# A change to a kernel

A Trainium2 kernel in Tile. Each change is traced through the code before it is run; then its result is given, and at the end why.

## The inputs

From the reference program:

~~~python
D_MODEL = 1024
BATCH = 1
SEQ = 256
DEPTH = 2
GRID_W = 64
CTX_LEN = 256
HEAD_DIM = 64
MIX_W = D_MODEL
Q_BLOCK = 128
ROPE_THETA = 10000.0
DIFF_HEADS = MIX_W // 2 // (2 * HEAD_DIM)
DIFF_QK = DIFF_HEADS * 2 * HEAD_DIM
DIFF_V = DIFF_HEADS * 2 * HEAD_DIM
GQA_HEADS = MIX_W // 2 // HEAD_DIM
GQA_KV_HEADS = max(1, GQA_HEADS // 4)
GQA_GROUP = GQA_HEADS // GQA_KV_HEADS
GQA_Q = GQA_HEADS * HEAD_DIM
GQA_KV_W = GQA_KV_HEADS * HEAD_DIM
AB_Q = DIFF_QK + GQA_Q
AB_KV = DIFF_QK + DIFF_V + 2 * GQA_KV_W
AB_OUT = DIFF_V + GQA_Q
WINDOW = 128
WIN_HEADS = MIX_W // 2 // HEAD_DIM
WIN_KV_HEADS = max(1, WIN_HEADS // 4)
WIN_GROUP = WIN_HEADS // WIN_KV_HEADS
WIN_Q = WIN_HEADS * HEAD_DIM
WIN_KV_W = WIN_KV_HEADS * HEAD_DIM
NA_HEADS = MIX_W // 2 // HEAD_DIM
NA_W = NA_HEADS * HEAD_DIM
NA_ROWS_MAX = 8
NA_COLS = 16
CD_Q = WIN_Q + NA_W
CD_KV = 2 * WIN_KV_W + 2 * NA_W
CD_OUT = WIN_Q + NA_W
N_GROUPS = 4
EXPERTS_PER_GROUP = 8
TOP_K_IN_GROUP = 2
MOE_BLOCK = 128
def setup_inputs(seed=0):
    out = dict(first_inputs(seed))
    for name, value in second_inputs(seed + 1).items():
        if name != "x":
            out[name + "_2"] = value
    return out
def setup_inputs(seed=0):
    import zlib
    import numpy as np
    out = dict(_drawn_inputs(seed))
    spreads = {}
    factors = {'mod_b': 5.454,
     'diff_lambda': 7.594,
     'diff_subln_g': 52.28,
     'gqa_qk_g': 63.425,
     'cd_w_out': 4.265,
     'win_sink': 40.815,
     'na_rpb': 51.881,
     'moe_b_group': 64.0,
     'moe_b_router': 54.472,
     'attn_sinks_2': 8.0}
    for name, (base, spread) in spreads.items():
        noise = np.random.default_rng([zlib.crc32(name.encode()), seed]).standard_normal(out[name].shape)
        drawn = base * np.exp(spread * noise) if base else spread * noise
        out[name] = jnp.asarray(drawn.astype(out[name].dtype))
    for name, factor in factors.items():
        out[name] = (out[name] * factor).astype(out[name].dtype)
    return out
~~~

## The kernel

This version passes the check below. Parts that the changes do not touch are left out, as marked.

~~~python
import math
from contextlib import ExitStack, contextmanager
import numpy as np
import concourse.bass as bass
import concourse.tile as tile
from concourse import mybir
F32 = mybir.dt.float32
F32R = mybir.dt.float32r
I32 = mybir.dt.int32
AF = mybir.ActivationFunctionType
ALU = mybir.AluOpType
AX = mybir.AxisListType
ENG = mybir.EngineType
PSUM = bass.MemoryType.PSUM
DRAM = bass.MemoryType.DRAM
P = 128
D = 1024
KT = 8
ALPHA = 4.0 ** 0.25
LN_EPS = 1e-5
RMS_EPS = 1e-6
# ... lines 22 to 27 stand in the diff
HEAD_PAIRS = [0, 4, 1, 5, 2, 6, 3, 7]
def _dense_layout():
    lay, n = {}, 0
    for name, count, half in (
        ("ab_in", 5, True), ("ab_out", 2, False), ("cd_in", 5, True), ("cd_out", 2, False),
        *((f"{s}{l}", c, h) for l in range(2) for s, c, h in (
            ("proj", 14, True), ("br_a", 1, False), ("br_b", 1, False), ("br_c", 1, False),
            ("out", 2, False), ("ffn", 11, False), ("down", 6, True))),
    ):
        lay[name] = (n, count, half)
        n += count
    return lay, n
DENSE, N_DENSE = _dense_layout()
C_IDENT, C_TRI, C_ONES, C_IOTA, C_ROPE, C_PIDX = 0, 128, 256, 384, 512, 768
C_PART, C_IOTAM = C_PIDX + 1, C_PIDX + 3
N_CONST = C_IOTAM + 2 * P
def _constants():
    c = np.zeros((P, N_CONST), np.float32)
    p = np.arange(P)
    c[:, C_IDENT:C_IDENT + P] = np.eye(P)
    c[:, C_TRI:C_TRI + P] = p[:, None] < p[None, :]
# ... lines 49 to 59 left out
    for tt in range(2):
# ... lines 61 to 68 left out
    m[0, :, 0:256] = np.where(dist >= 0, dist, BIG)
    m[0, :, 256:512] = np.where((dist >= 0) & (dist < 128), dist, BIG)
    for tt in range(2):
        dq = (tt * P + p)[:, None] - np.arange(256)[None, :]
        m[1, :, tt * 256:tt * 256 + 256] = np.where(np.abs(dq) <= 128, 0.0, -BIG)
# ... lines 74 to 78 left out
class Builder:
    def __init__(self, ctx, tc, io, stop=None):
        self.tc, self.nc, self.io, self.stop = tc, tc.nc, io, stop
        nc = self.nc
        pool = lambda **k: ctx.enter_context(tc.tile_pool(**k))
        self.cpool = pool(name="const", bufs=1)
# ... lines 85 to 91 left out
    def constants(self):
        nc = self.nc
        c = self.cpool.tile([P, N_CONST], F32, name="cst")
        nc.scalar.dma_start(c, self.io["cst"])
        self.cst = c
        self.ident = c[:, C_IDENT:C_IDENT + P]
        self.tri = c[:, C_TRI:C_TRI + P]
        self.ones = c[:, C_ONES:C_ONES + P]
        self.iota = c[:, C_IOTA:C_IOTA + P]
        self.pidx = c[:, C_PIDX:C_PIDX + 1]
        self.brow = self.cpool.tile([P, N_BROW], F32, name="brow")
        nc.scalar.dma_start(self.brow, self.io["brow"].partition_broadcast(P))
        self.lncols = self.cpool.tile([P, 16, KT], F32, name="lncols")
        nc.scalar.dma_start(self.lncols, self.io["lncols"])
        self.mhalf = self.cpool.tile([P, 16], F32, name="mhalf")
        nc.vector.memset(self.mhalf, -0.5)
    def wpiece(self, src):
        pool = self.wpool
        if self.wextra is not None and self.wcount % (WRING + self.wextra[1]) >= WRING:
# ... lines 111 to 115 left out
    def dense(self, name, i, hs):
# ... lines 117 to 119 left out
        for a in range(1 if half and i == count - 1 else 2):
            w = self.wpiece(self.io["wd"][n0 + i][:, 2048 * a:2048 * a + 2048])
            for b in range(2):
# ... lines 123 to 127 left out
                parts.append((h, lo))
# ... lines 129 to 148 left out
    def bankB(self):
        return self.bank(self.side if self.lane else "B")
# ... lines 151 to 163 left out
    def to_hilo(self, src, n, xh, xl, k0, tok, scale=None, cols=None, pool=None):
# ... lines 165 to 167 left out
        for g in range(0, n, 4):
            m = min(4, n - g)
            b = self.bankB().rearrange("p (k t) -> p k t", k=4)
            for k in range(m):
                nc.tensor.transpose(b[:, k], src[g + k], self.ident)
            h = xh[:, k0 + g:k0 + g + m, tok:tok + P]
            lo = xl[:, k0 + g:k0 + g + m, tok:tok + P]
            if cols is not None:
# ... lines 176 to 183 left out
            if scale is None:
# ... lines 185 to 190 left out
    def silu_c(self, pool):
        nc = self.nc
        cc = pool.tile([P, KT * 32], F32, name="cc")
        nc.scalar.dma_start(cc, self.io["cc"])
        th = pool.tile([P, KT * 32], F32, name="cth")
        nc.scalar.activation(th, cc, AF.Tanh, scale=0.5)
        sc = self.cpool.tile([P, KT, 32], F32, name="sc")
# ... lines 198 to 207 left out
    def mods(self, l, g, pool, ev):
# ... lines 209 to 211 left out
        nc.scalar.dma_start(mb, self.io["modb"][l, g])
        for i in range(4):
            if i:
                yield
            for kk in range(2):
                k = 2 * i + kk
                w = self.wpiece(self.io["wmod"][l, g, i][:, kk * 2048:kk * 2048 + 2048])
# ... lines 219 to 223 left out
        if g == 0:
            b = self.bankB().rearrange("p (c s) -> p c s", c=4)
            for c in range(4):
                nc.tensor.transpose(b[:, c], row[:, c * P:c * P + P], self.ident)
            v = b.rearrange("p c (j r) -> p j c r", j=4)
            for r in range(2):
                sc = self.cpool.tile([P, KT], F32, name=f"scol{l}{r}")
                sh = self.cpool.tile([P, KT], F32, name=f"hcol{l}{r}")
# ... lines 232 to 238 left out
                self.cols[l].append((sc, sh))
        elif g == 1:
            self.sh2 = self.cpool.tile([64, 512], F32, tag="sh2", name="sh2")
# ... lines 242 to 244 left out
        else:
            nc.vector.tensor_scalar(row[0:64], row[0:64], 1.0, None, ALU.add)
            gb = []
            for i in range(2):
                t = ev.tile([P, 512], F32, tag="ev", name="gb")[0:64]
                nc.scalar.dma_start(t, self.io["lnp"][l, i])
                nc.vector.tensor_tensor(t, row[0:64], t, ALU.mult)
                gb.append(t)
# ... lines 253 to 277 left out
    def rope(self, src, dst, tt, heads, pool):
# ... lines 279 to 281 left out
        cos = self.cst[:, o:o + 64].unsqueeze(1).to_broadcast([P, heads, 64])
# ... lines 283 to 286 left out
        for half in range(2):
            sn = self.cst[:, o + 64 + 32 * half:o + 96 + 32 * half].unsqueeze(1).to_broadcast([P, heads, 32])
# ... lines 289 to 291 left out
    def rms_heads(self, src, dst, heads, grow, pool):
# ... lines 293 to 298 left out
        nc.vector.tensor_reduce(ss, sq, AX.X, ALU.add)
        r = self.rsqrt(ss, 1.0 / 64, RMS_EPS, heads)
        d3 = dst.rearrange("p (h d) -> p h d", d=64)
        nc.vector.tensor_tensor(d3, s3, r.unsqueeze(2).to_broadcast([P, heads, 64]), ALU.mult)
        nc.vector.tensor_tensor(d3, d3, grow.unsqueeze(1).to_broadcast([P, heads, 64]), ALU.mult)
    def transpose_out(self, src, n, dst, scale=None):
        nc = self.nc
        b = self.bankB().rearrange("p (k t) -> p k t", k=4)
        for k in range(n):
            nc.tensor.transpose(b[:, k], src[:, k * P:k * P + P], self.ident)
        if scale is None:
# ... lines 310 to 312 left out
    def scores(self, q, k, n):
        s = []
        for i in range(2):
# ... lines 316 to 318 left out
            s.append(b)
        return s
    def softmax_pair(self, s, n, pool, sink=None):
        nc = self.nc
        mx = self.sm(2)
        for i in range(2):
            nc.vector.reduce_max(mx[:, i:i + 1], s[i][:, :n], axis=AX.X)
        if sink is not None:
# ... lines 327 to 331 left out
        for i in range(2):
            p = pool.tile([P, 512], F32, tag="p", name="p")
            nc.scalar.activation(p[:, :n], s[i][:, :n], AF.Exp, bias=nm[:, i:i + 1], accum_out=ss[:, i:i + 1])
            ps.append(p)
        if sink is not None:
# ... lines 337 to 344 left out
    def pt(self, p, n, pool, eng=0):
        nc = self.nc
        b = self.bankB().rearrange("p (k t) -> p k t", k=4)
        m = n // P
        for k in range(m):
            nc.tensor.transpose(b[:, k], p[:, k * P:k * P + P], self.ident)
# ... lines 351 to 356 left out
    def pipeline(self, units):
        last = None
        for front, back in units:
            r = front()
            if last:
                last()
            last = lambda back=back, r=r: back(*r)
        last()
# ... lines 365 to 367 left out
    def heads_out(self, out, ob, rs):
        self.nc.vector.tensor_tensor(
            out.rearrange("p c (h d) -> p c h d", h=2), ob.rearrange("p (c h d) -> p c h d", c=4, h=2),
            rs.rearrange("p (c h) -> p c h", c=4).unsqueeze(3).to_broadcast([P, 4, 2, 64]), ALU.mult)
    def project(self, sl, xh, xl, tts, cols, evac, tick=False):
        for tt in tts:
# ... lines 374 to 381 left out
    def lam(self, pool):
# ... lines 383 to 386 left out
        s = self.cpool.tile([P, 2], F32, name="lams")
        nc.vector.tensor_reduce(s, pr, AX.X, ALU.add)
        e = self.cpool.tile([P, 2], F32, name="lame")
        nc.scalar.activation(e, s, AF.Exp)
        nl = self.cpool.tile([P, 1], F32, name="nlam")
# ... lines 392 to 394 left out
        sg = self.cpool.tile([P, P], F32, name="sublng")
        nc.vector.tensor_scalar(sg, self.brow[:, B_SUBLN:B_SUBLN + P], 1.0 - _lambda_init(0), None, ALU.mult)
        self.sublng = sg
    def layer0_attention(self, ctx):
        tc, nc, io = self.tc, self.nc, self.io
# ... lines 400 to 404 left out
        with tc.tile_pool(name="xin", bufs=1) as xp:
# ... lines 406 to 409 left out
            for _ in range(4):
# ... lines 411 to 413 left out
            for tt in range(4):
                if tt == 1:
                    w0 = self.dense("ab_in", 0, hp)
                with tc.issue_after(self.wlast):
                    nc.sync.dma_start(xin[tt], io["x" if tt < 2 else "ctx"][(tt % 2) * P:(tt % 2) * P + P])
                self.to_hilo(xin[tt], KT, xh, xl, 0, tt * P, cols=self.cols[0][tt // 2], pool=ev)
        with ExitStack() as c2:
# ... lines 421 to 447 left out
            def kvg_evac(tt, acc):
# ... lines 449 to 455 left out
                self.transpose_out(t, 1, kg[:, tt * P:tt * P + P].unsqueeze(1))
            def keys(tt):
                return (0, 512) if tt < 2 else (256, 256)
            def diff(tt):
# ... lines 460 to 467 left out
                def back(h, ps, ss):
                    if h == 0:
                        st["ob"] = self.bankB()
# ... lines 471 to 482 left out
                    nc.vector.tensor_tensor(o3, b3, rs.unsqueeze(2).to_broadcast([P, 4, P]), ALU.mult)
# ... lines 484 to 486 left out
                    nc.vector.tensor_reduce(sv, sq, AX.X, ALU.add)
                    r = self.rsqrt(sv, 1.0 / P, RMS_EPS, 4)
                    nc.vector.tensor_tensor(o3, o3, r.unsqueeze(2).to_broadcast([P, 4, P]), ALU.mult)
                    nc.vector.tensor_tensor(o3, o3, self.sublng.unsqueeze(1).to_broadcast([P, 4, P]), ALU.mult)
                return [(lambda h=h: front(h), lambda *r, h=h: back(h, *r)) for h in range(4)]
            def gqa(tt):
# ... lines 493 to 497 left out
                def back(i, ps, ss):
                    if i == 0:
                        st["ob"], st["rs"] = self.bankB(), self.sm(8)
# ... lines 501 to 528 left out
    def out_and_norm(self, l, name, hp, xh, xl, ev, tts, ctx, route):
        tc, nc, io = self.tc, self.nc, self.io
# ... lines 531 to 534 left out
        def residual(i):
            def f(tt, acc):
                t = ev.tile([P, 512], F32, tag="ev", name="t")
                c = slice(i * 512, i * 512 + 512)
                hs = self.h(tt)[:, c]
                nc.vector.tensor_tensor(t, acc, rows[tt // 2][0][:, c], ALU.mult)
                nc.vector.scalar_tensor_tensor(hs, hs, ALPHA, t, ALU.mult, ALU.add)
                if i == 1:
                    finish(tt)
            return f
        def finish(tt):
            h = self.h(tt)
            self.normalize(h)
            f = tp.tile([P, D], F32, tag="f", name="f")
            nc.vector.tensor_tensor(f, h, rows[tt // 2][1], ALU.mult)
            nc.vector.tensor_tensor(f, f, rows[tt // 2][2], ALU.add)
            nc.gpsimd.dma_start(self.fbuf[tt * P:tt * P + P], f)
            route(tt, f)
        for i in range(2):
            self.project(self.dense(name, i, hp), xh, xl, tts, 512, residual(i))
    def gather(self, src, tab, c, dst):
# ... lines 556 to 561 stand in the diff
        fbuf, logits = self.fbuf, self.logits
        ybuf = self.dram.tile([2 * T, D], F32, name=f"ybuf{l}")
        def mt(shape, name, dt=F32):
# ... lines 565 to 570 stand in the diff
            nc.gpsimd.memset(xg, 0.0)
        L = logits
        g = L[:, :, 0:4]
        gmax = mt([P, nt], "gmax")
        nc.vector.tensor_reduce(gmax, g, AX.X, ALU.max)
        sub = mt([P, nt, 4], "gsub")
        gb = gmax.unsqueeze(2).to_broadcast([P, nt, 4])
        nc.vector.tensor_tensor(sub, g, gb, ALU.subtract)
        nc.scalar.activation(sub, sub, AF.Exp)
        gs = mt([P, nt], "gs")
        nc.vector.tensor_reduce(gs, sub, AX.X, ALU.add)
# ... lines 582 to 599 stand in the diff
            nc.vector.tensor_tensor(sel[:, t].rearrange("p e g -> p g e"),
                                    L[:, t, 4:36].rearrange("p (g e) -> p g e", g=4),
                                    ohg[:, t].unsqueeze(2).to_broadcast([P, 4, 8]), ALU.mult)
        ein = mt([P, nt, 8], "ein")
        nc.vector.tensor_reduce(ein, sel, AX.X, ALU.add)
        oh1, v1 = first_hot(ein, 8, "f1")
        ein2 = mt([P, nt, 8], "ein2")
        nc.vector.scalar_tensor_tensor(ein2, oh1, -BIG, ein, ALU.mult, ALU.add)
        oh2, v2 = first_hot(ein2, 8, "f2")
        E = [mt([P, nt, NE], f"E{a}") for a in range(2)]
        for a, oh in enumerate((oh1, oh2)):
            for t in range(nt):
                nc.vector.tensor_tensor(E[a][:, t].rearrange("p (g e) -> p g e", g=4),
                                        ohg[:, t].unsqueeze(2).to_broadcast([P, 4, 8]),
                                        oh[:, t].unsqueeze(1).to_broadcast([P, 4, 8]), ALU.mult)
        EE = mt([P, nt, NE], "EE")
        nc.vector.tensor_tensor(EE, E[0], E[1], ALU.add)
        EC = mt([P, nt, NE], "EC")
# ... lines 618 to 653 stand in the diff
        nc.tensor.matmul(mb[0:NE, 0:NE], lhsT=eix, rhs=uh, start=True, stop=True)
        mb2 = self.bankB()
        nc.tensor.matmul(mb2[0:NE, 0:NE], lhsT=cnt, rhs=uh, start=True, stop=True)
        meta = keep([1, 2 * NE], "meta", I32)
        nc.vector.tensor_copy(meta[:, 0:NE], mb[0:1, 0:NE])
        nc.vector.tensor_copy(meta[:, NE:2 * NE], mb2[0:1, 0:NE])
        ubase = mt([P, NE], "ubase")
        nc.vector.tensor_scalar(ubase, urow, float(T), None, ALU.mult)
        rank = self.bankB()[:, 0:nt * NE].rearrange("p (t e) -> p t e", t=nt)
        nc.tensor.matmul(rank, lhsT=self.tri, rhs=EE, start=True, stop=False)
        nc.tensor.matmul(rank, lhsT=self.ones, rhs=EC, start=False, stop=True)
        pos = mt([P, 2, nt], "pos")
        pm = mt([P, nt, NE], "pm")
        nc.vector.tensor_tensor(pm, rank, ubase.unsqueeze(1).to_broadcast([P, nt, NE]), ALU.add)
        tmp = mt([P, nt, NE], "ptmp")
        for a in range(2):
            nc.vector.tensor_tensor(tmp, E[a], pm, ALU.mult)
            nc.vector.tensor_reduce(pos[:, a], tmp, AX.X, ALU.add)
        posi = mt([P, 2, nt], "posi", I32)
        nc.vector.tensor_copy(posi, pos)
        phi, plo = [], []
        for name, c, op, out in (("hi", 7, ALU.logical_shift_right, phi), ("lo", 127, ALU.bitwise_and, plo)):
            i = mt([P, 2, nt], f"{name}i", I32)
            nc.vector.tensor_scalar(i, posi, c, None, op)
            f = mt([P, 2, nt], f"{name}f")
            nc.vector.tensor_copy(f, i)
            out.append(f)
        phi, plo = phi[0], plo[0]
        def rows_of(src):
            x = mt([P, GC], "sx")
            nc.vector.tensor_scalar(x, src, 0.0, float(1 << 16), ALU.is_equal, ALU.mult)
            nc.vector.tensor_tensor(x, x, src, ALU.add)
            return x
        GC = NE * nt
        tb, sb, qb = (self.bankB()[:, 0:GC] for _ in range(3))
        obs = {}
        for out, parts in ((tb, self.iota[:, 0:P]), (sb, self.cst[:, C_IOTAM:C_IOTAM + P]),
                           (qb, self.cst[:, C_IOTAM + P:C_IOTAM + 2 * P])):
            for t in range(nt):
                for a in range(2):
                    if out is tb:
                        tok = self.sm(1)
                        nc.vector.tensor_scalar(tok, self.pidx, float(a * T + t * P + 1), None, ALU.add)
                        obs[t, a] = mt([P, GC], f"ob{t}{a}_", F32R)
                        nc.vector.tensor_scalar(obs[t, a], self.iota[:, 0:GC], phi[:, a, t:t + 1], tok,
                                                ALU.is_equal, ALU.mult)
                    oa = rp.tile([P, P], F32R, tag="oa", name="oa", bufs=2)
                    nc.vector.tensor_scalar(oa, parts, plo[:, a, t:t + 1], None, ALU.is_equal)
                    nc.tensor.matmul(out, lhsT=oa, rhs=obs[t, a],
                                     start=t == 0 and a == 0, stop=t == nt - 1 and a == 1)
            if out is tb:
                tx = rows_of(tb)
                gx = mt([P, GC], "gx")
                nc.vector.tensor_scalar(gx, tb, float(T), float(T), ALU.is_gt, ALU.mult)
                gtab = keep([P, GC], "gtab", I32)
                nc.vector.scalar_tensor_tensor(gtab, tx, -1.0, gx, ALU.add, ALU.subtract)
                meta2 = keep([1, 2 * NE], "meta2", I32)
                nc.vector.scalar_tensor_tensor(meta2, gtab[0:1, 0:2 * NE], 0.0, meta, ALU.mult, ALU.add)
        def gather(c, xg):
            return self.gather(fbuf, gtab, c, xg)
        for u in range(AHEAD):
            self.gathered = gather(u * nt, XG[u]).ins
        stabs = [keep([P, GC], "stab", I32)]
        nc.vector.tensor_scalar(stabs[0], tx, -1.0, None, ALU.add)
        for i, b in enumerate((sb, qb)):
            sx = rows_of(b)
            nc.vector.tensor_scalar(sx, sx, -1.0, float(2 << i), ALU.add, ALU.mult)
            stabs.append(keep([P, GC], f"stab{i}", I32))
            nc.vector.tensor_scalar(stabs[-1], sx, self.cst[:, C_PART + i:C_PART + i + 1], None, ALU.add)
        e2 = mt([P, nt], "e2")
        nc.vector.tensor_tensor(e2, v2, v1, ALU.subtract)
        nc.scalar.activation(e2, e2, AF.Exp)
        den = mt([P, nt], "den")
# ... lines 727 to 731 left out
        return meta, meta2, gtab, stabs, rw, XG, ybuf
    def expert_weights(self, src):
        return [[self.wpiece(src(i, slice(2048 * a, 2048 * a + 2048))) for a in range(2)] for i in range(3)]
    def experts(self, l, nt, mp, first, meta, meta2, gtab, stabs, XG, ybuf):
        tc, nc = self.tc, self.nc
        T = nt * P
        AHEAD = len(XG)
        wm = self.io["wmoe"][l]
        def gather(c, xg):
            self.gather(self.fbuf, gtab, c, xg)
        def rows_T(xg, xT):
            for i in range(2):
                xb = self.bankB().rearrange("p (k t) -> p k t", k=4)
                for k in range(4):
                    nc.tensor.transpose(xb[:, k], xg[:, (4 * i + k) * P:(4 * i + k + 1) * P], self.ident)
                nc.vector.tensor_copy(xT[:, 4 * i:4 * i + 4], xb)
        def scatter(parts, c, ys):
            nc.gpsimd.indirect_dma_start(
                out=ybuf.rearrange("r (m d) -> (r m) d", m=1 << parts),
                out_offset=bass.IndirectOffsetOnAxis(ap=stabs[parts][:, c:c + 1], axis=0), in_=ys, in_offset=None,
                bounds_check=(2 * T << parts) - 1, oob_is_err=False)
        def w2slice(W, k, a, n):
            return W[2][k // 2][:, k % 2 * D + a:k % 2 * D + a + n]
        def wslice(W, m, k, f):
            return W[m][k // 4][:, k % 4 * 512 + f * 256:k % 4 * 512 + f * 256 + 256]
        def quarter(c, W, xT, between):
            hb = self.bankB()[:, 0:128].rearrange("p (k t) -> p k t", k=2)
            hT = mp.tile([P, 4, P], F32, tag="hT", name="hT", bufs=2)[:, 0:2, 0:64]
            acc = self.bankA()[:, 0:256]
            for k in range(KT):
                for m in range(2):
                    for f in range(2):
                        r = 64 * m + 32 * f
                        nc.tensor.matmul(acc[r:r + 32], lhsT=xT[:, k, 0:32], rhs=wslice(W, m, k, f),
# ... lines 766 to 770 left out
            for i in range(2):
                nc.tensor.transpose(hb[:, i], s[:, i * P:i * P + P], self.ident[0:64, 0:64])
            nc.vector.tensor_copy(hT, hb)
            yb = self.bankA()[:, 0:256]
            for k in range(4):
                for m in range(4):
                    nc.tensor.matmul(yb[32 * m:32 * m + 32], lhsT=hT[:, k % 2, 32 * (k // 2):32 * (k // 2) + 32],
                                     rhs=w2slice(W, k, 256 * m, 256), start=k == 0, stop=k == 3)
# ... lines 779 to 781 left out
        def half(c, W, xT, between):
            hb = self.bankB()[:, 0:256].rearrange("p (k t) -> p k t", k=4)
            hT = mp.tile([P, 4, P], F32, tag="hT", name="hT", bufs=2)
            for f in range(2):
                acc = self.bankA()[:, 0:256]
                for k in range(KT):
                    for m in range(2):
                        nc.tensor.matmul(acc[64 * m:64 * m + 64], lhsT=xT[:, k, 0:64], rhs=wslice(W, m, k, f),
# ... lines 790 to 795 left out
                for i in range(2):
                    nc.tensor.transpose(hb[:, 2 * f + i], s[:, i * P:i * P + P], self.ident[0:64, 0:64])
                nc.vector.tensor_copy(hT[:, 2 * f:2 * f + 2, 0:64], hb[:, 2 * f:2 * f + 2])
            yb = self.bankA()
            for k in range(4):
                for m in range(2):
                    nc.tensor.matmul(yb[64 * m:64 * m + 64], lhsT=hT[:, k, 0:64],
                                     rhs=w2slice(W, k, m * 512, 512), start=k == 0, stop=k == 3)
# ... lines 804 to 806 left out
        def full(c, W, xT, between):
            hb = self.bankB().rearrange("p (k t) -> p k t", k=4)
            hT = mp.tile([P, 4, P], F32, tag="hT", name="hT", bufs=2)
            for f in range(2):
                acc = [self.bankA()[:, 0:256] for _ in range(2)]
                for m in range(2):
                    for k in range(KT):
                        nc.tensor.matmul(acc[m], lhsT=xT[:, k], rhs=wslice(W, m, k, f),
                                         start=k == 0, stop=k == KT - 1)
                s = mp.tile([P, 256], F32, tag="s", name="s", bufs=2)
                nc.scalar.activation(s, acc[0], AF.Silu)
                nc.vector.tensor_tensor(s, s, acc[1], ALU.mult)
                if f == 0:
                    between()
                for i in range(2):
                    nc.tensor.transpose(hb[:, 2 * f + i], s[:, i * P:i * P + P], self.ident)
                nc.vector.tensor_copy(hT[:, 2 * f:2 * f + 2], hb[:, 2 * f:2 * f + 2])
            yb = [self.bankA() for _ in range(2)]
            for k in range(4):
                for m in range(2):
                    nc.tensor.matmul(yb[m], lhsT=hT[:, k], rhs=w2slice(W, k, m * 512, 512),
                                     start=k == 0, stop=k == 3)
            ys = mp.tile([P, D], F32, tag="y0", name="ys", bufs=2)
# ... lines 830 to 839 stand in the diff
            nc.gpsimd.memset(xe, 0.0)
# ... lines 841 to 850 stand in the diff
            if not last:
                with tc.If(after > P):
                    gather((u + 1) * nt + 1, XE[(u + 1) % 2])
            def between():
                if not last:
                    rows_T(XG[(u + 1) % AHEAD], XT[(u + 1) % 2])
            def group(g, xT):
                b = (lambda: None) if g else between
                c = u * nt + g
                with tc.If(n > P * g + 32) as more:
                    with tc.If(n > P * g + 64) as big:
                        full(c, W, xT, b)
                        if g + 1 < nt:
                            with tc.If(n > P * (g + 1)):
                                if g:
                                    gather(c + 1, XE[u % 2])
                                rows_T(XE[u % 2], XT[2])
                                group(g + 1, XT[2])
                    with big.Else():
                        half(c, W, xT, b)
# ... lines 871 to 877 stand in the diff
        with tc.If(n0 > P):
            gather(1, XE[0])
        unit(0, n0)
    def combine(self, l, ybuf, rw, gates, nt, ctx):
        tc, nc, io = self.tc, self.nc, self.io
        tp = ctx.enter_context(tc.tile_pool(name=f"ct{l}", bufs=2))
        for tt in range(nt):
            y = []
            for a in range(2):
                t = tp.tile([P, D], F32, tag=f"y{a}", name="y")
                r0 = (a * nt + tt) * P
                nc.sync.dma_start(t, ybuf[r0:r0 + P])
                y.append(t)
            h = self.h(tt)
            nc.scalar.activation(y[0], y[0], AF.Copy, scale=rw[:, 0, tt:tt + 1])
            nc.vector.scalar_tensor_tensor(y[0], y[1], rw[:, 1, tt:tt + 1], y[0], ALU.mult, ALU.add)
            nc.vector.tensor_tensor(y[0], y[0], gates[tt // 2], ALU.mult)
            nc.vector.scalar_tensor_tensor(h, h, ALPHA, y[0], ALU.mult, ALU.add)
            self.normalize(h)
    def layer1_attention(self, ctx, after_inputs):
        tc, nc, io = self.tc, self.nc, self.io
# ... lines 899 to 903 left out
        for tt in range(4):
            self.to_hilo(self.h(tt), KT, xh, xl, 0, tt * P, cols=self.cols[1][tt // 2], pool=ev)
        after_inputs()
        with ExitStack() as c2:
# ... lines 908 to 915 left out
            nc.scalar.dma_start(wins, io["masks"][1])
# ... lines 917 to 928 left out
            def kvw_evac(tt, acc):
# ... lines 930 to 935 left out
                self.transpose_out(t, 1, kw[:, tt * P:tt * P + P].unsqueeze(1))
            def attend(kind, tt):
# ... lines 938 to 940 left out
                def front(i):
                    sc = self.scores(qs[:, i], kn[:, i] if kind else kw, 512)
                    for j in range(2):
                        bias = win
                        if kind:
                            bias = pp.tile([P, 256], F32, tag="nb", name="nb", bufs=4)
                            nc.gpsimd.dma_start(bias, io["nabias"][tt, 2 * i + j])
# ... lines 948 to 950 left out
                def back(i, ps, ss):
                    if i == 0:
                        st["ob"], st["rs"] = self.bankB(), self.sm(8)
# ... lines 954 to 957 left out
                        nc.vector.reciprocal(rs[:, hd:hd + 1], ss[:, j:j + 1])
                        t = self.pt(ps[j], 512, pp, j)
                        self.av(ob[:, hd * 64:hd * 64 + 64], t, [V[:, k, c:c + 64] for k in range(4)])
                    if i == 3:
                        self.heads_out(qs, ob, rs)
                        if not kind:
                            self.to_hilo([qs[:, k] for k in range(4)], 4, xh, xl, 0, tt * P)
                return [(lambda i=i: front(i), lambda *r, i=i: back(i, *r)) for i in range(4)]
            self.project(self.dense("cd_in", 0, hp), xh, xl, range(2), 512, t_evac(qn, 0.125))
            self.project(self.dense("cd_in", 1, hp), xh, xl, range(4), 512, t_evac(kn, None))
            self.project(self.dense("cd_in", 2, hp), xh, xl, range(4), 512, v_evac)
            self.pipeline(attend(1, 0) + attend(1, 1))
            with self.filling():
                self.project(self.dense("cd_in", 3, hp), xh, xl, range(2), 512, qw_evac)
            with self.filling():
                self.project(self.dense("cd_in", 4, hp), xh, xl, range(4), 256, kvw_evac)
            for tt in range(2):
                self.to_hilo([qn[:, k, tt * P:tt * P + P] for k in range(4)], 4, xh, xl, 4, tt * P)
            self.pipeline(attend(0, 0) + attend(0, 1))
        return hp, xh, xl, ev
    def router(self, l, nt, pool):
# ... lines 979 to 985 stand in the diff
            fT = pool.tile([P, KT, P], F32, tag="fT", name="fT")
            for g in range(2):
                b = self.bankB().rearrange("p (k t) -> p k t", k=4)
                for k in range(4):
                    nc.tensor.transpose(b[:, k], f[:, (4 * g + k) * P:(4 * g + k + 1) * P], self.ident)
                nc.scalar.activation(fT[:, 4 * g:4 * g + 4], b, AF.Copy)
            lb = self.bankB()
# ... lines 993 to 998 stand in the diff
            self.to_hilo(self.hlat[:, tt], KT, xh, xl, 0, tt * P,
                         cols=(self.lncols[:, i], self.lncols[:, i + 1]), pool=ev)
    def residual_rows(self, i, pool):
        rows = [self.bcast(self.io["rows"][i + j:i + j + 1], pool, name=f"ln{j}") for j in range(2)]
        for tt in range(2):
            self.gain_bias(self.hlat[:, tt], *rows, self.nc.gpsimd)
    def block2(self, l):
        tc, nc, io = self.tc, self.nc, self.io
        with ExitStack() as ctx:
            pool = lambda **k: ctx.enter_context(tc.tile_pool(**k))
            hp = pool(name=f"hi2{l}", bufs=6)
            xp = pool(name=f"xT2{l}", bufs=1)
            ev = pool(name=f"ev2{l}", bufs=5)
            def xT():
                return [xp.tile([P, KT, 256], F32R, tag=f"x{a}", name=f"x2{a}") for a in "hl"]
            xh, xl = xT()
            with ExitStack() as c1:
                self.banks(c1, **BANKS2)
                self.lane = 1
                self.take(6 + 4 * l, xh, xl, ev)
                self.mixer2(l, c1, hp, xh, xl, ev, xT)
# ... lines 1020 to 1022 left out
    def mixer2(self, l, ctx, hp, xh, xl, ev, xT):
        tc, nc, io = self.tc, self.nc, self.io
# ... lines 1025 to 1028 left out
        nc.scalar.dma_start(cw, io["convw"][l])
        with ExitStack() as c1:
# ... lines 1031 to 1040 left out
            nc.scalar.dma_start(dists, io["masks"][0])
# ... lines 1042 to 1048 left out
            def kva_evac(tt, acc):
# ... lines 1050 to 1052 left out
                self.transpose_out(t, 1, ak[:, tt * P:tt * P + P].unsqueeze(1))
# ... lines 1054 to 1068 left out
            def attend(kind, tt):
# ... lines 1070 to 1082 left out
                def back(i, ps, ss):
                    if i == 0:
                        st["ob"], st["rs"] = self.bankB(), self.sm(8)
# ... lines 1086 to 1110 left out
        mp = ctx.enter_context(tc.tile_pool(name=f"mg{l}", bufs=1))
# ... lines 1112 to 1136 left out
        for tt in range(2):
# ... lines 1138 to 1148 left out
    def ffn2(self, l, ctx, hp, ev, xT):
        tc, nc, io = self.tc, self.nc, self.io
# ... lines 1151 to 1156 left out
        if l == 1:
            rows = [self.bcast(io["rows"][14 + i:15 + i], fp, name=f"fln{i}") for i in range(2)]
# ... lines 1159 to 1167 left out
        acc = [[self.bankA() for _ in range(2)] for _ in range(2)]
        for i in range(6):
            nk = 4 if i < 5 else 2
            sl = self.dense(f"down{l}", i, hp)
            for tt in range(2):
                s = slice(tt * P, tt * P + P)
                for half in range(2):
                    for kk in range(nk):
                        k = 4 * i + kk
                        wh, wl = sl(kk * D + half * 512, 512)
                        self.mm3(acc[tt][half], gh[:, k, s], gl[:, k, s], wh, wl, k == 0, k == 21)
        for tt in range(2):
            h = self.hlat[:, tt]
            for half in range(2):
                hs = h[:, half * 512:half * 512 + 512]
                nc.vector.scalar_tensor_tensor(hs, hs, ALPHA, acc[tt][half], ALU.mult, ALU.add)
            self.normalize(h)
            if l == 1:
                self.gain_bias(h, *rows, nc.vector)
                nc.scalar.dma_start(io["out"][tt * P:tt * P + P], h)
    def moe_scope(self, l, nt):
# ... lines 1189 to 1195 stand in the diff
            nx = 7 if l == 0 else 9
# ... lines 1197 to 1202 stand in the diff
                meta, meta2, gtab, stabs, rw, XG, ybuf = self.route_tokens(l, nt, mp, rp)
                rows = [self.bcast(self.io["rows"][4 * l + i:4 * l + i + 1], gp, f"ln{i}", bp) for i in range(2)]
                gates = [self.bcast(self.mrow[l][r:r + 1, 3], gp, f"gate{r}", bp) for r in range(nt // 2)]
                with tc.issue_after(self.gathered):
                    for tt in range(nt):
# ... lines 1208 to 1214 stand in the diff
    def h(self, tt):
        return self.hlat[:, tt] if tt < 2 else self.hctx[:, tt - 2]
    def build(self):
        tc, nc, io = self.tc, self.nc, self.io
        def right(name):
            cm = tc.tile_pool(name=name, bufs=1, side="right")
            return cm, cm.__enter__().tile([P, 2, D], F32, name=name)
        with ExitStack() as ctx:
            self.banks(ctx, **BANKS0)
            hp, xh, xl, ev = self.layer0_attention(ctx)
            cm_lat, self.hlat = right("hlat")
            cm_ctx, self.hctx = right("hctx")
            for tt in range(4):
                nc.scalar.dma_start(self.h(tt), io["x" if tt < 2 else "ctx"][(tt % 2) * P:(tt % 2) * P + P])
            rp = ctx.enter_context(tc.tile_pool(name="rt0", bufs=1))
            self.out_and_norm(0, "ab_out", hp, xh, xl, ev, range(4), ctx, self.router(0, 4, rp))
        self.moe_scope(0, 4)
        with ExitStack() as ctx:
            self.banks(ctx, **BANKS1)
            hp, xh, xl, ev = self.layer1_attention(ctx, lambda: cm_ctx.__exit__(None, None, None))
            rp = ctx.enter_context(tc.tile_pool(name="rt1", bufs=1))
# ... lines 1236 to 1243 left out
def tile_kernel(tc, io, **k):
    with ExitStack() as ctx:
        Builder(ctx, tc, io, **k).build()
def _pack(w, cols):
    k, n = w.shape
    return [np.ascontiguousarray(w[:, a:a + cols].reshape(k // P, P, -1).transpose(1, 0, 2)).reshape(P, -1)
            for a in range(0, n, cols)]
def _pack_rows(w, kt):
    k, n = w.shape
    return [np.ascontiguousarray(w[a:a + kt * P].reshape(-1, P, n).transpose(1, 0, 2)).reshape(P, -1)
            for a in range(0, k, kt * P)]
def pack_inputs(inputs):
# ... lines 1256 to 1259 left out
    def put(name, tiles):
        n0, count, _ = DENSE[name]
        assert len(tiles) == count, (name, len(tiles))
        for i, t in enumerate(tiles):
            wd[n0 + i, :, :t.shape[1]] = t
# ... lines 1265 to 1300 left out
    wmoe = np.empty((2, NE, 3, P, 4096), f32)
    wmoe[:, :, 0] = a["moe_w1"].reshape(2, NE, KT, P, 512).transpose(0, 1, 3, 2, 4).reshape(2, NE, P, 4096)
    wmoe[:, :, 1] = a["moe_w3"].reshape(2, NE, KT, P, 512).transpose(0, 1, 3, 2, 4).reshape(2, NE, P, 4096)
    wmoe[:, :, 2] = a["moe_w2"].reshape(2, NE, 4, P, D).transpose(0, 1, 3, 2, 4).reshape(2, NE, P, 4096)
# ... lines 1305 to 1319 left out
    nab = np.where(inside[None], a["na_rpb"][0][:, ro, co], f32(-BIG)).astype(f32)
    nab = np.ascontiguousarray(nab.reshape(8, 2, P, 256).transpose(1, 0, 2, 3))
    cst, masks = _constants()
    return {
        "cst": cst, "masks": masks, "brow": brow[None], "rows": rows, "lncols": lncols, "lnp": lnp, "x": a["x"][0], "ctx": a["ctx"][0], "cc": cc.reshape(P, -1),
        "modb": modb, "wmod": wmod, "wd": wd, "wmoe": wmoe, "wr": wr, "convw": convw, "nabias": nab,
    }
def kernel(**inputs):
    import concourse.bacc as bacc
    from concourse.bass_utils import run_bass_kernel_spmd
    nc = bacc.Bacc("TRN2", target_bir_lowering=False, num_devices=1)
    arrays, io = {}, {}
    for name, v in pack_inputs(inputs).items():
        v = np.ascontiguousarray(v)
        arrays[f"in_{name}"] = v
        io[name] = nc.dram_tensor(f"in_{name}", v.shape, mybir.dt.from_np(v.dtype), kind="ExternalInput").ap()
    io["out"] = nc.dram_tensor("out", (256, D), F32, kind="ExternalOutput").ap()
    with context(nc) as tc:
        tile_kernel(tc, io)
    r = run_bass_kernel_spmd(nc, [arrays], core_ids=[0])
    return np.asarray(r.results[0]["out"]).reshape(1, 256, D)
~~~

## The check

Each version is built for the chip and then run in the instruction-level simulator with its race detector on. The run must end, and the outputs must be finite and agree with the reference within bounds. A version can fail by a data race, a semaphore race, a deadlock, NaN or inf, wrong values, a read of memory that it has not written, or a refusal by the build. The simulator fills memory that was never written with NaN and refuses most reads of bytes that still belong to an earlier tile. Tile gives a tile its slot at its first write; tiles of one tag take their slots in the order in which the code first writes them, while other ready work may be reordered; a deadlock over slots is found when the kernel is built.

## Change 1, to the kernel above

~~~diff
--- before.py
+++ after.py
@@ -22,6 +22,7 @@
 BIG = 1e30
 NE = 32
 WRING = 6
+MADE = "made from the routing of this launch"
 BANKS0 = {"A": 2, "T": 1, "S": 2, "B": 3}
 BANKS1 = {"A": 2, "T": 1, "S": 2, "B": 3}
 BANKS2 = {"A": 3, "S": 2, "B": 3}
@@ -556,6 +557,37 @@
         return self.nc.gpsimd.indirect_dma_start(
             out=dst, out_offset=None, in_=src, in_offset=bass.IndirectOffsetOnAxis(ap=tab[:, c:c + 1], axis=0),
             bounds_check=src.shape[0] - 1, oob_is_err=False)
+    def first_hot(self, vals, nt, n, make):
+        nc = self.nc
+        p = vals.shape[0]
+        m = make([nt], "m")
+        nc.vector.tensor_reduce(m, vals, AX.X, ALU.max)
+        eq = make([nt, n], "e")
+        nc.vector.tensor_tensor(eq, vals, m.unsqueeze(2).to_broadcast([p, nt, n]), ALU.is_equal)
+        io_b = self.iota[0:p, 64:64 + n].unsqueeze(1).to_broadcast([p, nt, n])
+        nc.vector.scalar_tensor_tensor(eq, eq, -64.0, io_b, ALU.mult, ALU.add)
+        ix = make([nt], "i")
+        nc.vector.tensor_reduce(ix, eq, AX.X, ALU.min)
+        oh = make([nt, n], "o")
+        io_0 = self.iota[0:p, 0:n].unsqueeze(1).to_broadcast([p, nt, n])
+        nc.vector.tensor_tensor(oh, io_0, ix.unsqueeze(2).to_broadcast([p, nt, n]), ALU.is_equal)
+        return oh, m, ix
+    def pick(self, l, L, pool):
+        nc = self.nc
+        def hot(vals, n, name):
+            return self.first_hot(vals, 1, n, lambda s, x: pool.tile([1, *s], F32, name=f"pk{name}{x}{l}"))
+        ohg, _, gi = hot(L[:, :, 0:4], 4, "g")
+        sel = pool.tile([1, 8, 4], F32, name=f"pksel{l}")
+        nc.vector.tensor_tensor(sel.rearrange("p e g -> p g e"), L[:, 0, 4:36].rearrange("p (g e) -> p g e", g=4),
+                                ohg[:, 0].unsqueeze(2).to_broadcast([1, 4, 8]), ALU.mult)
+        ein = pool.tile([1, 1, 8], F32, name=f"pkein{l}")
+        nc.vector.tensor_reduce(ein[:, 0], sel, AX.X, ALU.add)
+        self.picked = self.cpool.tile([1, 2], I32, tag="picked", name="picked")
+        for a in range(2):
+            oh, _, ei = hot(ein, 8, a)
+            nc.vector.scalar_tensor_tensor(self.picked[:, a:a + 1], gi, 8.0, ei, ALU.mult, ALU.add)
+            if a == 0:
+                nc.vector.scalar_tensor_tensor(ein, oh, -BIG, ein, ALU.mult, ALU.add)
     def route_tokens(self, l, nt, mp, rp):
         tc, nc, io = self.tc, self.nc, self.io
         T = nt * P
@@ -565,6 +597,13 @@
             return rp.tile(shape, dt, name=f"{name}{l}")
         def keep(shape, name, dt=F32):
             return mp.tile(shape, dt, name=f"{name}{l}")
+        units = mt([NE, NE], "units")
+        nc.vector.tensor_copy(units, self.iota[0:NE, 0:NE])
+        nc.vector.memset(units[:, 0:1], -1.0)
+        lift = mt([P, 2, NE], "lift")
+        for a in range(2):
+            nc.vector.tensor_scalar(lift[:, a], self.ones[:, 0:NE], self.ident[:, 0:1], float(4096 >> a),
+                                    ALU.mult, ALU.mult)
         AHEAD = 3
         XG = [keep([P, D], f"xg{i}_") for i in range(AHEAD)]
         for xg in XG:
@@ -582,18 +621,7 @@
         gw = mt([P, nt], "gw")
         nc.vector.reciprocal(gw, gs)
         def first_hot(vals, n, name):
-            m = mt([P, nt], name + "m")
-            nc.vector.tensor_reduce(m, vals, AX.X, ALU.max)
-            eq = mt([P, nt, n], name + "e")
-            nc.vector.tensor_tensor(eq, vals, m.unsqueeze(2).to_broadcast([P, nt, n]), ALU.is_equal)
-            io_b = self.iota[:, 64:64 + n].unsqueeze(1).to_broadcast([P, nt, n])
-            nc.vector.scalar_tensor_tensor(eq, eq, -64.0, io_b, ALU.mult, ALU.add)
-            ix = mt([P, nt], name + "i")
-            nc.vector.tensor_reduce(ix, eq, AX.X, ALU.min)
-            oh = mt([P, nt, n], name + "o")
-            io_0 = self.iota[:, 0:n].unsqueeze(1).to_broadcast([P, nt, n])
-            nc.vector.tensor_tensor(oh, io_0, ix.unsqueeze(2).to_broadcast([P, nt, n]), ALU.is_equal)
-            return oh, m
+            return self.first_hot(vals, nt, n, lambda s, x: mt([P, *s], name + x))[:2]
         ohg, _ = first_hot(g, 4, "fg")
         sel = mt([P, nt, 8, 4], "sel")
         for t in range(nt):
@@ -618,36 +646,39 @@
         nc.vector.memset(EC[:, 0], 0.0)
         for t in range(1, nt):
             nc.vector.tensor_tensor(EC[:, t], EC[:, t - 1], EE[:, t - 1], ALU.add)
-        cb = self.bankB()
-        cnt_ps = cb[0:NE, 0:NE]
+        cnt_ps, size_ps, srow = (self.bankB()[0:NE, 0:NE] for _ in range(3))
         for t in range(nt):
             nc.tensor.matmul(cnt_ps, lhsT=EE[:, t], rhs=self.ones[:, 0:NE], start=t == 0, stop=t == nt - 1)
         cnt = mt([NE, NE], "cnt")
         nc.vector.tensor_copy(cnt, cnt_ps)
-        crow = self.bankB()[0:NE, 0:NE]
-        for t in range(nt):
-            nc.tensor.matmul(crow, lhsT=self.ones[:, 0:NE], rhs=EE[:, t], start=t == 0, stop=t == nt - 1)
-        before = mt([NE, NE - 1], "before")
-        others = crow[:, 1:NE]
-        nc.vector.tensor_scalar(before, self.iota[0:NE, 1:NE], self.pidx[0:NE], None, ALU.is_lt)
-        nc.vector.scalar_tensor_tensor(before, others, cnt[:, 0:1], before, ALU.is_equal, ALU.mult)
-        nc.vector.scalar_tensor_tensor(before, others, cnt[:, 0:1], before, ALU.is_gt, ALU.add)
+        for out in (size_ps, srow):
+            for t in range(nt + 2):
+                x = EE[:, t] if t < nt else E[t - nt][:, 0]
+                y = self.ones[:, 0:NE] if t < nt else lift[:, t - nt]
+                w, m = (x, y) if out is size_ps else (y, x)
+                nc.tensor.matmul(out, lhsT=w, rhs=m, start=t == 0, stop=t == nt + 1)
+        size = mt([NE, 1], "size")
+        nc.vector.tensor_copy(size, size_ps[:, 0:1])
+        before = mt([NE, NE], "before")
+        nc.vector.tensor_scalar(before, self.iota[0:NE, 0:NE], self.pidx[0:NE], None, ALU.is_lt)
+        nc.vector.scalar_tensor_tensor(before, srow, size, before, ALU.is_equal, ALU.mult)
+        nc.vector.scalar_tensor_tensor(before, srow, size, before, ALU.is_gt, ALU.add)
         rn = mt([NE, 2], "rn")
         nc.vector.tensor_reduce(rn[:, 0:1], before, AX.X, ALU.add)
-        used = mt([NE, NE - 1], "used")
-        nc.vector.tensor_scalar(used, others, 0.0, None, ALU.is_gt)
+        used = mt([NE, NE], "used")
+        nc.vector.tensor_scalar(used, srow, 0.0, None, ALU.is_gt)
         nc.vector.tensor_reduce(rn[:, 1:2], used, AX.X, ALU.add)
         uc = mt([NE, 1], "uc")
+        nc.vector.tensor_scalar(rn, rn, -2.0, None, ALU.add)
         nc.vector.scalar_tensor_tensor(uc, rn[:, 1:2], -1.5, rn[:, 0:1], ALU.add, ALU.subtract)
         nc.vector.tensor_tensor(uc, uc, rn[:, 0:1], ALU.min)
-        nc.vector.tensor_scalar(uc, uc, 2.0, 2.0, ALU.mult, ALU.add)
-        nc.vector.tensor_scalar(uc, self.pidx[0:NE], 0.0, uc, ALU.is_gt, ALU.mult)
+        nc.vector.tensor_scalar(uc, uc, 2.0, 3.0, ALU.mult, ALU.add)
         uh = mt([NE, NE], "uh")
-        nc.vector.tensor_scalar(uh, self.iota[0:NE, 0:NE], uc, None, ALU.is_equal)
+        nc.vector.tensor_scalar(uh, units, uc, None, ALU.is_equal)
         eix = mt([NE, NE], "eix")
         nc.vector.tensor_scalar(eix, self.ones[0:NE, 0:NE], self.pidx[0:NE], None, ALU.mult)
         ua = mt([NE, P], "ua")
-        nc.vector.tensor_scalar(ua, self.ones[0:NE], uc, None, ALU.mult)
+        nc.vector.tensor_scalar(ua, self.ones[0:NE], uc, 0.0, ALU.mult, ALU.max)
         urow = self.bankB()[:, 0:NE]
         nc.tensor.matmul(urow, lhsT=ua, rhs=self.ident[0:NE, 0:NE], start=True, stop=True)
         mb = self.bankB()
@@ -830,10 +861,9 @@
             nc.scalar.activation(ys[:, 0:512], yb[0], AF.Copy)
             nc.vector.tensor_copy(ys[:, 512:1024], yb[1])
             scatter(0, c, ys)
-        made = "made from the counts of this launch"
         def load(src, i, hi, **k):
             return nc.values_load(src[0:1, i:i + 1], min_val=0, max_val=hi,
-                                  skip_runtime_bounds_check_because=made, **k)
+                                  skip_runtime_bounds_check_because=MADE, **k)
         XE = [mp.tile([P, D], F32, name=f"xe{i}_{l}") for i in range(2)]
         XT = [mp.tile([P, KT, P], F32, name=f"xt{i}_{l}") for i in range(3)]
         for xe in XE:
@@ -841,10 +871,11 @@
         rows_T(XG[0], XT[0])
         def unit(u, n):
             last = u == NE - 1
-            W = first
-            if u:
-                e = [load(m, u, NE - 1, engines=[ENG.SP]) for m in ([meta, meta2] if u == 1 else [meta2])]
-                W = self.expert_weights(lambda i, c: wm[bass.ds(e[0 if i < 2 else -1], 1), i, :, c].rearrange("e p c -> p (e c)"))
+            if u > 1:
+                e = load(meta2, u, NE - 1, engines=[ENG.SP])
+                W = self.expert_weights(lambda i, c: wm[bass.ds(e, 1), i, :, c].rearrange("e p c -> p (e c)"))
+            else:
+                W = first[u]
             if u + AHEAD < NE:
                 gather((u + AHEAD) * nt, XG[u % AHEAD])
             after = None if last else load(meta2 if u else meta, NE + u + 1, T)
@@ -871,7 +902,9 @@
                 with more.Else():
                     quarter(c, W, xT, b)
             group(0, XT[u % 2])
-            if not last:
+            if u == 0:
+                unit(1, after)
+            elif not last:
                 with tc.If(after > 0):
                     unit(u + 1, after)
         n0 = load(meta, NE, T)
@@ -979,7 +1012,7 @@
         nc, io = self.nc, self.io
         wr = pool.tile([P, KT, 36], F32, name=f"wr{l}")
         nc.scalar.dma_start(wr, io["wr"][l])
-        self.logits = self.cpool.tile([P, nt, 36], F32, name=f"logits{l}")
+        self.logits = self.cpool.tile([P, 4, 36], F32, tag="logits", name="logits")[:, 0:nt]
         self.fbuf = self.dram.tile([nt * P, D], F32, name=f"fbuf{l}")
         lg = self.logits
         def route(tt, f):
@@ -993,6 +1026,8 @@
             for k in range(KT):
                 nc.tensor.matmul(lb[:, 0:36], lhsT=fT[:, k], rhs=wr[:, k], start=k == 0, stop=k == KT - 1)
             nc.vector.tensor_tensor(lg[:, tt], lb[:, 0:36], self.brow[:, B_BR + 36 * l:B_BR + 36 * l + 36], ALU.add)
+            if tt == 0:
+                self.pick(l, lg[0:1, 0:1], pool)
         return route
     def take(self, i, xh, xl, ev):
         for tt in range(2):
@@ -1189,7 +1224,12 @@
         tc = self.tc
         with ExitStack() as ctx:
             pool = lambda **k: ctx.enter_context(tc.tile_pool(**k))
-            first = self.expert_weights(lambda i, c: self.io["wmoe"][l, 0, i, :, c])
+            picked = [self.nc.values_load(self.picked[0:1, a:a + 1], min_val=0, max_val=NE - 1, engines=[ENG.SP],
+                                          skip_runtime_bounds_check_because=MADE) for a in range(2)]
+            def first(a):
+                return self.expert_weights(
+                    lambda i, c: self.io["wmoe"][l, bass.ds(picked[a], 1), i, :, c].rearrange("e p c -> p (e c)"))
+            W = [first(0)]
             self.banks(ctx, A=4, B=4)
             gp = pool(name=f"mrows{l}", bufs=1)
             mp = pool(name=f"moe{l}", bufs=1)
@@ -1197,6 +1237,7 @@
             cw = ExitStack()
             self.wextra = (cw.enter_context(tc.tile_pool(name=f"wx{l}", bufs=nx)), nx)
             self.wcount = WRING
+            W.append(first(1))
             with ExitStack() as c0:
                 rp = c0.enter_context(tc.tile_pool(name=f"route{l}", bufs=1))
                 bp = c0.enter_context(tc.tile_pool(name=f"mtmp{l}", bufs=2))
@@ -1208,7 +1249,7 @@
                         self.gain_bias(self.h(tt), *rows, self.nc.gpsimd)
             with ExitStack() as c1:
                 ep = c1.enter_context(tc.tile_pool(name=f"ex{l}", bufs=1))
-                self.experts(l, nt, ep, first, meta, meta2, gtab, stabs, XG, ybuf)
+                self.experts(l, nt, ep, W, meta, meta2, gtab, stabs, XG, ybuf)
             self.wextra = None
             cw.close()
             self.combine(l, ybuf, rw, gates, nt, ctx)
~~~

### Trace

**Step 1. Hunks in order.**
- `MADE`: the bounds-check string becomes a module constant.
- `first_hot`, `pick`: new methods on partition 0, with tiles from the router pool and `picked` [1,2] I32 in `cpool` under tag "picked".
- `units` [32,32] and `lift` [128,2,32]: new tiles in `rp`.
- The inner `first_hot` delegates to the method.
- Counts: three B banks `cnt_ps, size_ps, srow`; `before` and `used` widen to 32; new formulas for `rn`, `uc`, `uh`, `ua`.
- `load` uses `MADE`.
- `unit`: `W = first[u]` for u = 0, 1, and `meta2` alone from u = 2.
- `unit(1, after)` loses its `tc.If`.
- `logits`: one tag for both layers, [128,4,36], sliced to `nt`.
- `route`: `pick` is called at `tt == 0`.
- `moe_scope`: two register loads, `first(0)` before the banks and `first(1)` after `wextra`; `W` goes to `experts`.

**Step 2. `first_hot` and `pick`.** With p = 128, `self.iota[0:p, 64:64 + n]` equals the old slice and `[:2]` returns `oh, m`. `eq` becomes 64 + j − 64·eq, whose minimum is the first maximal index.

In `pick`, L is `lg[0:1, 0:1]`, shape [1,1,36], written by the `tensor_tensor(lg[:, tt], …)` just above it. `sel` [1,8,4] is fully written through its rearranged view, and `ein[:, 0]` covers all of [1,1,8]. `picked[:, a]` = 8·gi + ei lies in 0..31, the same index as `E[a]` under "p (g e)". The second pass masks with `-BIG`, as `ein2` does.

Could `pick` disagree with `route_tokens` for token 0? Both run the same vector operations on the same logits, so they give the same bits. Tile names carry `name`, `x` and `l`, so no live tiles share a slot. All inputs start at partition 0 in SBUF.

**Step 3. Shared tags.** Layer 1 allocates `logits` and `picked` again under one tag with `bufs=1`. Layer 0's logits are last read in `route_tokens(0)`, and its `picked` by the two `values_load` calls at the top of `moe_scope(0)`. Both precede layer 1's first writes in `out_and_norm`, so the slots can be released without a cycle. Reads go through `[:, 0:nt]`, and every such tt is written by `route`. The layer 1 calls are left out (lines 1236 to 1243).

**Step 4. `units` and `lift`.** `units[e, j]` = j, except column 0 = −1. `lift[p, a, :]` = 1·ident[p,0]·(4096 >> a), so partition 0 holds 4096 (a = 0) and 2048 (a = 1) and the other partitions hold 0. One pointer scalar plus one immediate is the form already used in `tensor_scalar(obs…)` and the removed `uc` line.

**Step 5. PSUM groups.** Three of the four B banks are taken. `cnt_ps` is copied to `cnt` at once.

For `size_ps`, t < nt gives EE[:, t]ᵀ·ones = count[e]. At t = nt, E[0][:, 0]ᵀ·lift[:, 0] adds 4096 at token 0's first expert A. At t = nt + 1, 2048 is added at its second expert B. `srow` swaps the operands and holds size[j] in each row.

Each group has its own bank, with `start=t == 0` and, for `size_ps` and `srow`, `stop=t == nt + 1`. The Trainium skill, "PSUM — Partial Sum Buffer", says the first matmul's flag clears the written-bits of that bank's quadrants, so no group disturbs another. The next requests are `urow` (fourth bank), `mb`, `mb2`, `rank`. By then the readers of the three banks (`cnt`, `size`, `before`, `used`) are already issued, and none depends on those later tiles. Each vector instruction reads only one PSUM tensor, `srow`, since `size` is an SBUF scalar. The largest size is 4096 + 512, an exact integer.

**Step 6. Unit numbers.** The counts are at most T = 512, below 2048, so A has rank 0 and B has rank 1. After `rn − 2`, r = rank − 2 and m = used − 2, and uc = 2·min(m − 1.5 − r, r) + 3.
- A: r = −2, min(m + 0.5, −2) = −2, uc = −1. This matches `units` column 0, and `ua` = max(−1, 0) = 0.
- B: r = −1, min(m − 0.5, −1) = −1, uc = 1.
- The other used experts have r = 0..m − 1. For m = 4: r = 0 gives 3; r = 1 gives min(1.5, 1), 5; r = 2 gives min(0.5, 2), 4; r = 3 gives −0.5, 2. The set is {2,3,4,5}.
- For m = 3: r = 0 gives 3, r = 1 gives 4, r = 2 gives 2.
- For m = 30: r = 14 gives min(14.5, 14), 31; r = 15 gives 13.5, 30; r = 29 gives 2. The maximum is 31.

The used experts fill units 0..used − 1 once each, without gaps.

**Step 7. Unused experts.** These have r ≥ m. r = m gives uc = 2·(−1.5) + 3 = 0, r = m + 1 gives −2, and so on through even numbers. Does 0 or a negative value collide with a unit? `units` contains neither 0 nor −2, only −1 and 1..31, so the `uh` row is zero. `ua` clamps to 0, and `pos` picks it only through `E[a]`, which is zero for an unused expert. The `memset(units[:, 0:1], -1.0)` closes this. `meta` holds A and B at 0 and 1, and the true counts from `cnt` at 32 onward, zero past the last used unit. That zero ends the `after > 0` chain.

**Step 8. `unit(1)` without the If.** Token 0 routes to B, so count[B] ≥ 1 and the removed condition was always true. `between()` in unit 0 writes `XT[1]` in `full`. The matching lines of `half` and `quarter` are left out. `W = first[1]` holds B's weights, consistent with step 6. `after` is loaded from `meta` at index 33, written by the copy from `mb2`. The branch is gone, but unit 1's `gather(4·nt, XG[1])` is still ordered after `rows_T(XG[1], …)` by tile tracking.

**Step 9. Weight slots.** `first(0)` takes six pieces, equal to `WRING = 6`. Then `wcount = WRING`, and the test `wcount % (WRING + nx) >= WRING` sends counts 6..11 to `wextra`, with nx = 7 or 9. So `first(1)` needs no ring slot while unit 0's weights are live.

In layer 0, unit 2 takes counts 12 (extra) and 13..17 (ring 0..4), freed by unit 0. Unit 3 takes 18 (ring) and 19..23 (extra), freed by unit 1. This is the sequence that unit 1 onward had before. The rest of `wpiece` is left out. No weight pool grows.

**Step 10. Register loads and space.** `picked` is fully written before the loads, and both loads go to `ENG.SP`, like `e`. The `bass.ds` source matches the shape of the dynamic form. The weight DMAs queued behind the load are MoE weights, so `pick` does not wait on them; the remaining `dense` pieces were issued earlier in the code. The new tiles are small, and `cpool` loses one logits tile. A total cannot be formed from the printed lines.

**Step 11. Forecast.** No printed line yields a fault. The riskiest new access is the early weight load through `picked`, which must match units 0 and 1. It is closed by the `lift` terms in the size matmuls together with `tensor_scalar(uc, uc, 2.0, 3.0, …)` and the −1 column of `units`. The remaining risk lies in space and in the unseen part of `wpiece`. The version is expected to pass.

Verdict before the run: it passes the check (chance of passing: 77 in 100).

### Result

The version passed the check.

## Why change 1 passed

A near version deadlocked:

~~~text
DeadlockException: Deadlock detected!
Tile w_5235 (needed by I-5231, BassTileConditionalBlock from kernel.py::906) is waiting for a slot of tag 'w' (without tag= or offset=, a tile's tag is its name) of pool 'wx0' (bufs=7); only 6 of that tag's slots are held (by w_3121, w_3123, w_3125, w_3127, w_3129, w_3131), but this control-flow block can't start until as many are free as its body uses.
If the tiles on a line above must be live at the same time, raise bufs= for their tag or give some of them another tag.
  line 1376, in kernel: with context(nc) as tc:
~~~

From that version to this one:

~~~diff
--- before.py
+++ after.py
@@ -903,5 +903,7 @@
                     quarter(c, W, xT, b)
             group(0, XT[u % 2])
-            if not last:
+            if u == 0:
+                unit(1, after)
+            elif not last:
                 with tc.If(after > 0):
                     unit(u + 1, after)
~~~

The weak place is the `If` around unit 1. The deciding condition, as the message puts it for this block: this control-flow block can't start until as many slots of the tag are free as its body uses.

`W.append(first(1))` runs after `self.wcount = WRING`. The test `wcount % (WRING + self.wextra[1]) >= WRING` therefore sends its six pieces (counts 6 to 11) to `wx0`, which has 7 slots. These are likely w_3121 to w_3131, and unit 1 reads them.

In the near version unit 1 stands inside `with tc.If(after > 0):`, which is line 906. Every nested unit's `If` comes from that same line, and the message does not say which of them I-5231 is; w_5235 is numbered just after it, which fits the nested `If` around unit 2. Either way the six tiles are read only inside the `If` around unit 1, and the message shows them still held. One slot is free, but the nested units need more: count 12 for unit 2, then 19 to 23 for unit 3. So w_5235 waits, and the block cannot start.

`if u == 0: unit(1, after)` moves unit 1 out of its `If`, so its tiles are released before the `If` around unit 2 opens. Dropping the condition is sound because unit 1 is token 0's second expert, whose count is at least 1.

The kernel before the change has the same `If` around unit 1. There `first` was loaded before `wextra` was set, so `wx0` held nothing at entry.

On a chip. No chip run of this version is shown, and a pass in the simulator leaves that open.

The trace in hindsight. The trace reached the pass without the deciding reason. Step 8 treated the dropped `If` only as harmless, and step 11 ranked the `picked` load as riskiest. The near run shows the dropped `If` is needed. Step 9 counted 6..11 into `wextra` correctly but never set six held slots of seven against block entry.

Step 4 is false in citing `tensor_scalar(obs…)` for "One pointer scalar plus one immediate": that line has two pointer scalars, `phi[:, a, t:t + 1]` and `tok`. Step 1 is false in placing `first_hot` on partition 0 with router-pool tiles: that holds for its calls from `pick`, but `route_tokens` calls it on all 128 partitions with tiles from `rp`. The unit numbers in steps 6 and 7 recount correctly.

Steps 3, 8 and 9 rested on left-out lines (layer 1 calls, `half` and `quarter`, the `wpiece` counter). The pass settles space and slot order for the build and the simulator only.

To carry over. When a load is hoisted out of a `tc.If` whose body still reads those tiles and also allocates tiles of the same tag, subtract the held slots from `bufs` and compare the remainder with what each nested block that does not read those tiles uses. A removed `If` may be what frees those slots, so trace it both ways.
